# A change to a kernel

A Trainium2 kernel in raw Bass for eight cores. Each change is traced through the code before it is run; then its result is given, and at the end why.

## The inputs

From the reference program:

~~~python
D_MODEL = 2048
BATCH = 4
SEQ = 2048
DEPTH = 1
DEC_BATCH = 128
DEC_SEQ = 8
PAST_LEN = 16384
POOL_WINDOWS = (2, 4, 8, 16)
POOL_MAX = 16
D_POOL = D_MODEL // 2
POOL_GROUP = D_POOL // 4
POOL_OUT_GROUP = D_MODEL // 4
N_HEADS = 8
DK = 128
DV = 256
D_QK = N_HEADS * DK
D_V = N_HEADS * DV
RET_CHUNK = 128
ROPE_BASE = 10000.0
D_FF = 5632
CONV_K = 3
EPS = 1e-6
IN_SPLITS = (D_POOL, D_QK, D_QK, D_V, D_V, D_MODEL, D_MODEL)
N_IN = sum(IN_SPLITS)
def setup_inputs(seed: int = 0) -> dict:
    key = jax.random.key(seed)
    ks = jax.random.split(key, 20)
    f32 = jnp.float32
    nrm = lambda k, s: jax.random.normal(k, s, f32)
    return {
        "x_prompt": nrm(ks[0], (BATCH, SEQ, D_MODEL)),
        "x_sample": nrm(ks[1], (DEC_BATCH, DEC_SEQ, D_MODEL)),
        "state_pool": nrm(ks[2], (DEC_BATCH, POOL_MAX - 1, D_POOL)),
        "state_ret": 0.1 * nrm(ks[3], (DEC_BATCH, N_HEADS, DK, DV)),
        "state_conv": nrm(ks[4], (DEC_BATCH, CONV_K - 1, 2 * D_FF)),
        "g_pre_mix": 1.0 + 0.02 * nrm(ks[5], (D_MODEL,)),
        "w_in": nrm(ks[6], (D_MODEL, N_IN)) * D_MODEL ** -0.5,
        "w_pool": nrm(ks[7], (4, POOL_GROUP, POOL_OUT_GROUP)) * POOL_GROUP ** -0.5,
        "pool_scale": 1.0 + 0.1 * nrm(ks[8], (D_MODEL,)),
        "gn_gain": 1.0 + 0.02 * nrm(ks[9], (D_V,)),
        "w_out": nrm(ks[10], (D_MODEL, D_MODEL)) * D_MODEL ** -0.5,
        "g_post_mix": 1.0 + 0.02 * nrm(ks[11], (D_MODEL,)),
        "g_pre_ffn": 1.0 + 0.02 * nrm(ks[12], (D_MODEL,)),
        "w_up": nrm(ks[13], (D_MODEL, 2 * D_FF)) * D_MODEL ** -0.5,
        "conv_w": nrm(ks[14], (CONV_K, 2 * D_FF)) * CONV_K ** -0.5,
        "conv_b": 0.01 * nrm(ks[15], (2 * D_FF,)),
        "w_down": nrm(ks[16], (D_FF, D_MODEL)) * D_FF ** -0.5,
        "g_post_ffn": 1.0 + 0.02 * nrm(ks[17], (D_MODEL,)),
    }
~~~

## The kernel

This version passes the check below. Parts that the changes do not touch are left out, as marked.

~~~python
from contextlib import ExitStack
import numpy as np
import concourse.bass as bass
import concourse.mybir as mybir
from concourse.bass_utils import run_bass_kernel_spmd
F32 = mybir.dt.float32
BF16 = mybir.dt.bfloat16
AF = mybir.ActivationFunctionType
ALU = mybir.AluOpType
D = 2048
NIN = 11264
DFF = 5632
# ... lines 13 to 16 left out
NJ = 44
# ... lines 18 to 22 left out
LOOP = [9, 0, 1, 2, 3, 4, 5, 6, 7, 8]
NF = 1154
SUB = [(0, 386), (386, 770), (770, 1154)]
# ... lines 26 to 32 left out
    def up(self, key=None, n=1):
        self.count += n
        if key is not None:
            self.value[key] = self.count
        return n
# ... lines 38 to 47 left out
    def wait_ge(self, sem, key):
        self.reach(sem, sem.at(key, self.numbering))
    def wait_own(self, sem):
        self.reach(sem, sem.count)
# ... lines 52 to 61 left out
def hp_steps():
# ... lines 63 to 100 left out
    for fc in range(4):
# ... lines 102 to 108 left out
        for c in range(3):
            steps.append(("a", (fc, c)))
# ... lines 111 to 118 stand in the diff
DOWN_GROUPS = [[[0, 1, 2, 3, 4], [5, 6, 7, 8]], [[0, 1, 2], [3, 4, 5], [6, 7, 8]], [[0, 1, 2], [3, 4, 5], [6, 7, 8]],
               [[0], [1], [2], [3], [4], [5], [6], [7], [8]]]
# ... lines 121 to 124 left out
def build_program():
    nc = bass.Bass("TRN2", target_bir_lowering=False)
    def din(name, shape):
        return nc.dram_tensor(name, list(shape), F32, kind="ExternalInput").ap()
# ... lines 129 to 137 left out
    wqk_in = din("wqk", [4, 2, 128, 4096])
    wv_in = din("wv", [4, 2, 128, 4096])
    wu_in = din("wu", [4, 128, 4096])
    wg_in = din("wg", [4, 12, 128, 2048])
    wp_in = din("wp", [4, 128, 1024])
# ... lines 143 to 153 stand in the diff
    fgd = nc.dram_tensor("fgd", [9, 128, 1536], F32).ap()
    y_main = dout("y_main", [1024, D])
    y_s = dout("y_s", [128, D])
# ... lines 157 to 162 left out
    with es:
        A = {}
        def place(base, limit, *parts):
            o = base
            for name, nbytes in parts:
                A[name] = o
                o += (nbytes + 31) // 32 * 32
            assert o <= limit, (parts[0][0], o, limit)
            return o
        B_HT, B_MT, B_MISC, B_W, B_F, TOTAL = 0, 40960, 77888, 143936, 209472, 212800
        place(B_HT, B_MT, ("hT", 40960))
        place(B_MT, B_MISC, ("mT", 36928))
        place(B_F, TOTAL, ("tab", 2080), ("identb", 256), ("stat", 512), ("gns", 256))
# ... lines 176 to 184 stand in the diff
              ("uo", 1024), ("bands", 2560), ("wpool", 2048), ("qTm", 8192), ("st", 8192), ("Rb", 4096),
              ("kppm", 1024), ("spare", 544))
        place(A["st"], B_W, ("sret", 4 * NF), ("sr", 4 * NF), ("sa", 4 * NF))
        place(B_MISC, B_W, ("bx0", 8192), ("bx1", 8192), ("yg", 8192), ("bb0", 4096), ("bb1", 4096), ("GB", 8192), ("GF", 8192))
# ... lines 189 to 198 left out
        def V(name, nbytes, dt=F32, pat=None, boff=0, **kw):
            o = A[name] + boff
            ap = arena[:, o // 4:(o + nbytes) // 4]
            if dt == BF16:
                ap = ap.bitcast(BF16)
            if pat:
                ap = ap.rearrange(pat, **kw)
            return ap
# ... lines 207 to 212 left out
        def S(name):
            return Sem(es.enter_context(nc.semaphore(name)))
        p_tr, p_k, p_M, p_qk, p_v, p_u, p_R, p_att, p_g, p_out, p_h2, p_up, p_dn = map(S, (
            "p_tr", "p_k", "p_M", "p_qk", "p_v", "p_u", "p_R", "p_att", "p_g", "p_out", "p_h2", "p_up", "p_dn"))
        v_nrm, v_hT, v_rot0, v_M, v_rot, v_st, v_gn, v_uo, v_m, v_b, v_h2, v_cv, v_dn = map(S, (
            "v_nrm", "v_hT", "v_rot0", "v_M", "v_rot", "v_st", "v_gn", "v_uo", "v_m", "v_b", "v_h2", "v_cv", "v_dn"))
# ... lines 219 to 228 stand in the diff
        d_v = [S("d_v%d" % i) for i in range(2)]
        d_g = [S("d_g%d" % i) for i in range(6)]
        d_mask = [S("d_mask%d" % i) for i in range(2)]
        d_st = [S("d_st%d" % i) for i in range(4)]
        d_sto = [S("d_sto%d" % i) for i in range(4)]
# ... lines 234 to 240 left out
        d_dn = [S("d_dn%d" % i) for i in range(16)]
        d_fg = [S("d_fg%d" % i) for i in range(3)]
        d_fx = [S("d_fx%d" % i) for i in range(3)]
        d_dx = [S("d_dx%d" % i) for i in range(2)]
# ... lines 245 to 252 stand in the diff
        mT = V("mT", 36928, BF16, "p (k n) -> p k n", k=16)
        Mw = [V("mT", 8192, BF16, "p (k n) -> p k n", boff=9232 * i, k=16) for i in range(4)]
        Mall = V("mT", 36928, BF16, "p (q n) -> p q n", q=4)
        h2T = V("hT", 37376, BF16, "p (k n) -> p k n", k=16)[:, :, 14:1168]
        tab = V("tab", 2080)
# ... lines 258 to 266 left out
        stat = V("stat", 512)
        gns = [V("gns", 128, boff=128 * i) for i in range(2)]
        WK = [V(("QK", "Vw")[b], 16384, BF16, "p (k n) -> p k n", k=16) for b in range(2)]
        QK = V("QK", 16384, BF16, "p (k n) -> p k n", k=16)
        Vw = V("Vw", 16384, BF16, "p (k n) -> p k n", k=16)
# ... lines 272 to 278 stand in the diff
        cs0 = V("cs0", 3584, F32, "p (t c) -> p t c", t=7)
        cst = V("cs", 5120, F32, "p (t c) -> p t c", t=10)
        xa = [V("xa%d" % i, 4096, BF16) for i in range(2)]
# ... lines 282 to 299 left out
        bands = V("bands", 1024, BF16, "p (b n) -> p b n", b=4)
        bandh = V("bands", 512, BF16, "p (a n) -> p a n", boff=1024, a=2)
# ... lines 302 to 328 left out
        def xsrc(ti):
            if ti == SMP:
                return xs
            return xall[(7 + ti) * 128:(8 + ti) * 128, :]
# ... lines 333 to 336 left out
        def tensor_program(e, w):
# ... lines 338 to 342 left out
            def release(halves, *deps):
                for hf in halves:
# ... lines 345 to 355 stand in the diff
                    ins = e.transpose(out=pv[:, kc * 128:(kc + 1) * 128], in_=src[:, kc * 128:(kc + 1) * 128],
                                      identity=identb)
                ins.then_inc(p_tr.h, p_tr.up(idx))
                release(range(2 * pb, 2 * pb + 4), (v_hT, idx))
            def k_proj(blk, t, half=None):
                bank = (7 * blk + t) % 4
                if half != 1:
                    w.wait_ge(v_hT, t)
                    claim(2 * bank, 2 * bank + 1)
                for kc in range(16) if half is None else range(8 * half, 8 * half + 8):
                    w.wait_ge(d_wk[blk][kc // 8], "all")
# ... lines 367 to 372 left out
            w.wait_ge(d_ident, "all")
# ... lines 374 to 378 left out
            for t in range(1, 7):
                k_proj(0, t)
                if t + 2 <= 6:
# ... lines 382 to 389 stand in the diff
                    claim(2 * bank, 2 * bank + 1)
                    for t in range(7):
                        w.wait_ge(a_kp, (blk, t))
                        ins = e.matmul(PSf(bank), lhsT=htok[t][:, fc * 128:(fc + 1) * 128],
# ... lines 394 to 408 stand in the diff
                            ins = e.matmul(PSf(0), lhsT=hT[:, kc, ti * 128:(ti + 1) * 128], rhs=QK[:, kc, :],
                                           start=(kc == 0), stop=(kc == 15))
                        ins.then_inc(p_qk.h, p_qk.up((hp, n)))
                        release((0, 1), (v_rot, (hp, n)))
                    elif step in ("va", "vb"):
                        if step == "va":
                            claim(2, 3)
                        for kc in range(8) if step == "va" else range(8, 16):
                            w.wait_ge(d_v[kc // 8], hp)
# ... lines 418 to 422 left out
                    elif step == "u":
                        claim(4, 5)
                        w.wait_ge(d_u, hp)
# ... lines 426 to 500 left out
                    elif step == "ot":
# ... lines 502 to 504 left out
                        src = onS if n == 0 else on[n % 2]
# ... lines 506 to 536 left out
                    elif step == "g":
# ... lines 538 to 541 left out
                        c0, c1 = SUB[c]
# ... lines 543 to 550 left out
                    elif step == "a":
# ... lines 552 to 554 left out
                        c0, c1 = SUB[c]
# ... lines 556 to 573 left out
            for t in range(10):
                base = 4 * (t % 2)
                nr = 2 if t == CTX else 128
                c0, c1 = cols_of(t)
# ... lines 578 to 591 left out
            for item in UNITS:
# ... lines 593 to 596 left out
                c0, c1 = SUB[c]
# ... lines 598 to 600 left out
                for t in range(3 * c + 1, 3 * c + 4):
                    w.wait_ge(d_h2[t], "all")
# ... lines 603 to 628 left out
                        p_dn.value[("pc", 11 * nb + 10)] = p_dn.count
        RD = D ** -0.5
# ... lines 631 to 651 stand in the diff
                e.activation(out=xa[0], in_=htok[t], func=AF.Square, scale=RD,
                             accum_out=stat[:, 2 * t:2 * t + 1]).then_inc(a_nrm.h, a_nrm.up(("ss", t)))
            def weigh(blk, t):
                i = 7 * blk + t
                w.wait_ge(v_rot0, ("dt", t))
                w.wait_ge(v_rot0, (blk, t))
                for h in range(4):
# ... lines 659 to 687 stand in the diff
                e.activation(out=b[:, 16:18], in_=b[:, 16:18], func=AF.Sqrt, scale=1.0, bias=0.0).then_inc(
                    a_gn.h, a_gn.up(("sd", hp, n)))
            def normalise(hp, n, half):
                w.wait_ge(v_gn, ("rs", hp, n))
                dst = onS if n == 0 else on[n % 2]
                b = gns[n % 2]
                for h in range(2):
                    e.activation(out=dst[:, h * 256:(h + 1) * 256], in_=PH(half + h), func=AF.Identity,
                                 scale=b[:, 16 + h:17 + h], bias=b[:, 18 + h:19 + h]).then_inc(
                        a_gn.h, a_gn.up((hp, n)))
            for hp in range(4):
                for step, n in HP_STEPS:
                    ti = LOOP[n] if isinstance(n, int) and n < 10 else None
# ... lines 701 to 706 stand in the diff
                    elif step == "R":
                        w.wait_ge(v_st, ("R0", hp))
                        e.copy(out=Rbf, in_=Rf).then_inc(a_st.h, a_st.up(("R0", hp)))
                    elif step == "tr":
                        w.wait_ge(v_rot, (hp, n))
                        dst = kS if n == 0 else kpp[n % 2]
                        for h in range(2):
                            e.activation(out=dst[:, h, :], in_=qk[n % 2][:, 2 + h, :], func=AF.Copy,
                                         scale=zeta[:, is_smp(n), 2 * hp + h:2 * hp + h + 1]).then_inc(
# ... lines 716 to 728 left out
                    elif step == "z":
                        w.wait_ge(p_att, ("z", hp, n))
                        c0, c1 = cols_of(ti)
                        e.copy(out=zT[:, :, c0:c1], in_=PH(6).rearrange("p (c n) -> p c n", c=2)[:, :, 0:c1 - c0]
                               ).then_inc(a_z.h, a_z.up((hp, n)))
                    elif step == "ot":
                        w.wait_ge(p_att, ("ot", hp, n))
                        c0, c1 = cols_of(ti)
                        pv = PH(2 * ot_bank(n)).bitcast(BF16).rearrange("p (c n) -> p c n", c=4)
                        e.copy(out=mT[:, 4 * hp:4 * hp + 4, c0:c1], in_=pv[:, :, 128 - (c1 - c0):128]).then_inc(
                            a_T.h, a_T.up(("ot", hp, n)))
                    elif step == "cast":
                        w.wait_ge(d_st[n % 4], (hp, n))
# ... lines 742 to 744 left out
                    elif step == "g":
                        fc, wh, c = n
                        c0, c1 = SUB[c]
# ... lines 748 to 760 left out
            for t in range(10):
# ... lines 762 to 774 left out
                e.activation(out=bb[t % 2][0:nr, :], in_=ps[0:nr, base * 512:base * 512 + 2048], func=AF.Square,
                             scale=RD, accum_out=sa).then_inc(a_b.h, a_b.up(("ss", t)))
# ... lines 777 to 791 left out
            for item in UNITS:
# ... lines 793 to 796 left out
                c0, c1 = SUB[c]
# ... lines 798 to 815 left out
                else:
                    e.copy(out=uu[:, 770:1026], in_=pb[:, 0:256]).then_inc(a_cv.h, a_cv.up())
                    e.copy(out=uu[:, 1026:1186].rearrange("p (s c) -> p s c", s=16)[:, :, 2:10],
                           in_=pb[:, 256:384].rearrange("p (s c) -> p s c", s=16)).then_inc(a_cv.h, a_cv.up("smp"))
                    e.activation(out=cc[:, 768:1024], in_=pb[:, 0:256], func=AF.Identity, scale=w2, bias=bb_).then_inc(
                        a_cv.h, a_cv.up((un, c)))
                    w.wait_ge(v_cv, ("h", un))
                    w.wait_ge(a_cv, "smp")
                    e.activation(out=cc[:, 1024:1184], in_=uu[:, 1026:1186], func=AF.Identity, scale=w2,
                                 bias=bb_).then_inc(a_cv.h, a_cv.up(("all", un)))
# ... lines 826 to 828 left out
            for nb, groups in enumerate(DOWN_GROUPS):
                k0 = sum(len(g) for gs in DOWN_GROUPS[:nb] for g in gs)
                for t in range(9):
                    bank = (k0 + t) % 8
                    w.wait_ge(p_dn, (nb, t))
                    if nb == 0 and t == 0:
                        w.wait_ge(v_cv, ("act", NJ - 1))
                        w.wait_own(a_cv)
                        w.wait_own(a_gl)
                    w.wait_own(a_dn)
                    e.activation(out=junk, in_=PSf(bank), func=AF.Square, scale=RD,
                                 accum_out=stat[:, 80 + 4 * t + nb:81 + 4 * t + nb]).then_inc(
                        a_dn.h, a_dn.up((nb, t)))
                    if nb == 3:
                        c = 80 + 4 * t
                        w.wait_ge(v_dn, ("sum", t))
                        e.activation(out=stat[:, c + 2:c + 3], in_=stat[:, c:c + 1], func=AF.Sqrt, scale=1.0,
                                     bias=EPS).then_inc(a_dn.h, a_dn.up(("sd", t)))
                        dst = y_s if t == 8 else y_main[t * 128:(t + 1) * 128, :]
                        for q in range(2):
                            cs_ = slice(1024 * q, 1024 * (q + 1))
                            w.wait_ge(v_dn, ("y", t, q))
                            e.dma_start(out=dst[:, cs_], in_=fx[t % 3][:, cs_]).then_inc(
                                d_y[t % 3].h, d_y[t % 3].up(t, 16))
        def vector_program(e, w):
# ... lines 854 to 865 stand in the diff
                w.wait_own(sem)
                e.tensor_tensor(out=V("t1", 2048, F32, "p (g d) -> p g d", g=8),
                                in0=src.rearrange("p (g d) -> p g d", g=8), in1=bc(cs[:, 0:64], 0, 8),
                                op=ALU.mult).then_inc(sem.h, sem.up())
                sv = src.rearrange("p (h d) -> p h d", h=4)
                sinb = bc(cs[:, 64:128], 0, 4)
                e.scalar_tensor_tensor(out=t2[:, :, 0:64], in0=sv[:, :, 64:128], scalar=-1.0, in1=sinb, op0=ALU.mult,
                                       op1=ALU.mult).then_inc(sem.h, sem.up())
                e.tensor_tensor(out=t2[:, :, 64:128], in0=sv[:, :, 0:64], in1=sinb, op=ALU.mult).then_inc(
# ... lines 875 to 883 left out
            def weigh(t):
                ms = stat[:, 2 * t + 1:2 * t + 2]
                w.wait_ge(a_nrm, ("ss", t))
                e.tensor_scalar(out=ms, in0=stat[:, 2 * t:2 * t + 1], scalar1=EPS, scalar2=None,
                                op0=ALU.add).then_inc(v_rot0.h, v_rot0.up())
                w.wait_own(v_rot0)
                e.reciprocal(out=ms, in_=ms).then_inc(v_rot0.h, v_rot0.up())
# ... lines 891 to 899 stand in the diff
            for t in range(7):
                if t + 3 <= 6:
                    evict_x(t + 3)
                rotary0(0, t)
                if t + 1 <= 6:
# ... lines 905 to 925 stand in the diff
                if gn_last[n % 2] is not None:
                    w.wait_ge(a_gn, gn_last[n % 2])
# ... lines 928 to 938 left out
            def scales(hp, n):
# ... lines 940 to 942 left out
                e.reciprocal(out=b[:, 16:18], in_=b[:, 16:18]).then_inc(v_gn.h, v_gn.up())
                w.wait_own(v_gn)
                e.scalar_tensor_tensor(out=b[:, 18:20], in0=mv[:, :, 0], scalar=-1.0, in1=b[:, 16:18], op0=ALU.mult,
                                       op1=ALU.mult).then_inc(v_gn.h, v_gn.up(("rs", hp, n)))
            gn_last = [None, None]
# ... lines 948 to 954 stand in the diff
                for step, n in HP_STEPS:
                    ti = LOOP[n] if isinstance(n, int) and n < 10 else None
                    if step == "qk":
                        w.wait_ge(p_qk, (hp, n))
                        turn(PSf(0), cst[:, n, :], v_rot)
                        if n >= 2:
# ... lines 961 to 966 stand in the diff
                            w.wait_ge(d_np, (hp, 0) if n == 9 else (hp - 1, 9))
                        e.tensor_copy(out=uo, in_=PH(4)).then_inc(v_uo.h, v_uo.up((hp, n)))
                    elif step == "R":
                        w.wait_ge(p_R, hp)
                        if hp > 0:
                            w.wait_ge(d_nr, hp - 1)
# ... lines 973 to 983 left out
                    elif step == "sc":
                        w.wait_ge(p_att, ("sc", hp, n))
                        w.wait_ge(d_mask[hp % 2], hp)
                        e.tensor_tensor(out=STm[n % 2], in0=PH(6).rearrange("p (h n) -> p h n", h=2),
                                        in1=mask[hp % 2][:, is_smp(n)], op=ALU.mult).then_inc(
                            v_st.h, v_st.up(("S", hp, n)))
                    elif step == "o":
# ... lines 991 to 994 left out
                        for h in range(2):
                            e.scalar_tensor_tensor(out=Rf[:, h, :], in0=Rf[:, h, :], scalar=GC_P[2 * hp + h],
                                                   in1=PH(12 + h), op0=ALU.mult, op1=ALU.add).then_inc(
# ... lines 998 to 1017 left out
                    elif step == "g" and n[1] == 0:
                        fc, wh, c = n
                        c0, c1 = SUB[c]
# ... lines 1021 to 1034 left out
                    elif step == "a":
                        fc, c = n
                        c0, c1 = SUB[c]
# ... lines 1038 to 1129 left out
            w.wait_ge(d_gb, "ffn")
            k = 0
            for nb, groups in enumerate(DOWN_GROUPS):
                for t in range(9):
                    bank = k % 8
                    w.wait_ge(a_dn, (nb, t))
                    if nb < 3:
                        if k >= 3:
                            w.wait_ge(d_fg[k % 3], k - 3)
                        e.tensor_tensor(out=fs[k % 3], in0=PSf(bank), in1=GD[:, nb * 512:(nb + 1) * 512],
                                        op=ALU.mult).then_inc(v_dn.h, v_dn.up(("fg", nb, t)))
# ... lines 1141 to 1147 left out
                    e.tensor_tensor(out=f[:, 1536:2048], in0=PSf(bank), in1=GD[:, 1536:2048], op=ALU.mult).then_inc(
                        v_dn.h, v_dn.up(("fg", nb, t)))
                    w.wait_ge(a_dn, (3, t))
# ... lines 1151 to 1155 left out
                    w.wait_ge(a_dn, ("sd", t))
                    e.reciprocal(out=stat[:, c + 2:c + 3], in_=stat[:, c + 2:c + 3]).then_inc(v_dn.h, v_dn.up())
                    w.wait_own(v_dn)
                    w.wait_ge(d_dx[t % 2], t)
                    for q in range(2):
                        cs_ = slice(1024 * q, 1024 * (q + 1))
# ... lines 1162 to 1168 stand in the diff
                              (hp - 1, (i + 6) // 3, (i + 6) % 3, 2))
                e.dma_start(out=flat(G[i % 6]), in_=wg_in[hp, i]).then_inc(d_g[i % 6].h, d_g[i % 6].up((hp, i), 16))
# ... lines 1171 to 1178 left out
            def load_u(hp):
                if hp:
                    w.wait_ge(p_u, (hp - 1, 9))
                e.dma_start(out=flat(Uw), in_=wu_in[hp]).then_inc(d_u.h, d_u.up(hp, 16))
            def load_wo(kc):
# ... lines 1184 to 1191 left out
                e.dma_start(out=WO[:, kc, :], in_=wo_in[kc]).then_inc(d_wo[kc].h, d_wo[kc].up("all", 16))
            e.dma_start(out=identb, in_=ident_in).then_inc(d_ident.h, d_ident.up("all", 16))
# ... lines 1194 to 1196 left out
            def load_ht(t):
                e.dma_start(out=htok[t], in_=xall[t * 128:(t + 1) * 128, :]).then_inc(
# ... lines 1199 to 1202 left out
            load_wk(0, 1)
            for t in range(2, 7):
# ... lines 1205 to 1217 stand in the diff
                e.dma_start(out=bands, in_=bands_in[hp].rearrange("p (b n) -> p b n", b=4)).then_inc(
                    d_band.h, d_band.up(None, 16))
                e.dma_start(out=bandh[0:120], in_=bandh_in[hp].rearrange("p (b n) -> p b n", b=2)).then_inc(
                    d_band.h, d_band.up(None, 16))
                e.dma_start(out=spb[0:120], in_=sp_in[hp]).then_inc(d_band.h, d_band.up(hp, 16))
# ... lines 1223 to 1228 stand in the diff
                    if hp < 3:
                        if i < 2:
# ... lines 1231 to 1241 left out
            def load_up(j):
# ... lines 1243 to 1246 left out
                if j < 5:
                    w.wait_ge(p_out, 9)
                    w.wait_ge(d_h2[9], "all")
# ... lines 1250 to 1263 left out
            for j in range(NJ):
                load_up(j)
# ... lines 1266 to 1283 stand in the diff
                d_mask[0].h, d_mask[0].up(0, 16))
            def load_state(hp, s):
                if hp > 0 and s < 4:
                    w.wait_ge(v_m, ("m", hp - 1, 3))
                if s >= 4:
                    w.wait_ge(d_sto[s % 4], (hp, s - 4))
                e.dma_start(out=Rs[s % 4], in_=sr[s, 2 * hp:2 * hp + 2].rearrange("h d v -> d h v")).then_inc(
                    d_st[s % 4].h, d_st[s % 4].up((hp, s), 16))
            for hp in range(4):
                if hp < 3:
                    if hp > 0:
                        w.wait_ge(v_st, ("S", hp - 1, 9))
                    e.dma_start(out=mask[(hp + 1) % 2],
                                in_=mask_in[hp + 1].rearrange("p (a h n) -> p a h n", a=2, h=2)).then_inc(
                        d_mask[(hp + 1) % 2].h, d_mask[(hp + 1) % 2].up(hp + 1, 16))
                for s in range(4):
                    load_state(hp, s)
                w.wait_ge(v_uo, (hp, 0))
# ... lines 1302 to 1307 stand in the diff
                    if s >= 1 and s + 3 < 16:
                        load_state(hp, s + 3)
# ... lines 1310 to 1316 left out
            def load_bx(t):
# ... lines 1318 to 1322 left out
                e.dma_start(out=bx[t % 2][0:nr, :], in_=xsrc(t)[128 - nr:128, :]).then_inc(
                    d_bx[t % 2].h, d_bx[t % 2].up(t, 16))
            w.wait_ge(v_m, ("m", 3, 3))
            w.wait_ge(d_np, "all")
            w.wait_ge(d_nr, 3)
            load_bx(0)
            e.dma_start(out=GB, in_=gvec[0].partition_broadcast(128)).then_inc(d_gb.h, d_gb.up("mix", 16))
            load_bx(1)
            e.dma_start(out=GF, in_=gvec[2].partition_broadcast(128)).then_inc(d_gf.h, d_gf.up("all", 16))
            for t in range(10):
                if t > 0:
                    w.wait_ge(v_b, ("x1", t))
                    e.dma_start(out=x1d[t - 1], in_=bx[t % 2]).then_inc(d_x1[t % 2].h, d_x1[t % 2].up(t, 16))
                    w.wait_ge(v_b, ("xb", t))
                    c0, c1 = cols_of(t)
                    e.dma_start_transpose(out=h2T[:, :, c0:c1], in_=bb[t % 2]).then_inc(
# ... lines 1339 to 1403 left out
def _tables():
# ... lines 1405 to 1408 left out
    epsd = np.stack([EPS * g[None, :] ** (-2.0 * (r[:, None] + 1)), EPS * g[None, :] ** (-2.0 * (i8[:, None] + 1))],
                    axis=1)
    zeta = np.stack([DK ** -0.5 * g[None, :] ** (127.0 - r[:, None]), DK ** -0.5 * g[None, :] ** (7.0 - i8[:, None])],
                    axis=1)
# ... lines 1413 to 1415 left out
    masks = np.zeros((4, 128, 2, 2, 128), dtype=np.float64)
# ... lines 1417 to 1442 left out
def _cs_table(pos):
    half = DK // 2
    theta = (np.float32(10000.0) ** (-np.arange(half, dtype=np.float32) / np.float32(half))).astype(np.float32)
    ang = pos.astype(np.float32)[:, None] * theta[None, :]
    return np.concatenate([np.cos(ang), np.sin(ang)], axis=1).astype(np.float32)
def _rows_by_partition(w):
    return w.reshape(16, 128, w.shape[1]).transpose(1, 0, 2)
def kernel(x_prompt, x_sample, state_pool, state_ret, state_conv,
           g_pre_mix, w_in, w_pool, pool_scale, gn_gain, w_out, g_post_mix,
           g_pre_ffn, w_up, conv_w, conv_b, w_down, g_post_ffn, _cores=None):
    f32 = np.float32
    A_ = lambda a: np.ascontiguousarray(np.asarray(a, dtype=f32))
# ... lines 1455 to 1476 left out
    wup = np.stack([np.concatenate([wup_[:, :, 128 * j:128 * j + 128], wup_[:, :, DFF + 128 * j:DFF + 128 * j + 128]],
                                   axis=2).reshape(128, 4096) for j in range(NJ)])
    wdn = np.ascontiguousarray(w_down.reshape(11, 4, 128, 4, 512).transpose(3, 0, 2, 1, 4)).reshape(4, 11, 128, 2048)
    consts, masks = _tables()
    col16 = lambda a: A_(a).reshape(16, 128).T
    cw = A_(conv_w).reshape(3, 88, 128)
    cb_ = A_(conv_b).reshape(1, 88, 128)
# ... lines 1484 to 1490 stand in the diff
    band_cache = {}
    for c in cores:
        b, half = c // 2, c % 2
        if half == 1:
            xall = x_prompt[b]
            pos_all = np.arange(2048)
        else:
# ... lines 1498 to 1505 stand in the diff
        spc = state_pool[16 * c:16 * c + 16]
        scc = state_conv[16 * c:16 * c + 16].reshape(32, 88, 128).transpose(2, 1, 0)
        in_maps.append({
            "xall": np.ascontiguousarray(xall),
            "xs": np.ascontiguousarray(x_sample[16 * c:16 * c + 16].reshape(128, D)),
            "sp": np.ascontiguousarray(spc.reshape(2, 120, 4, 256).transpose(2, 1, 0, 3)),
            "spraw": np.ascontiguousarray(spc),
# ... lines 1513 to 1519 stand in the diff
        return res
    R = res.results
    y_prompt = np.zeros((4, 2048, D), f32)
    y_sample = np.zeros((128, 8, D), f32)
# ... lines 1524 to 1542 left out
~~~

## The check

Each version is built for the chip and then run in the instruction-level simulator with its race detector on. The run must end, and the outputs must be finite and agree with the reference within bounds. A version can fail by a data race, a semaphore race, a deadlock, NaN or inf, wrong values, a read of memory that it has not written, or a refusal by the build. The simulator fills memory that was never written with NaN and refuses most reads of bytes that still belong to an earlier tile.

## Change 1, to the kernel above

~~~diff
--- before.py
+++ after.py
@@ -111,8 +111,9 @@
         steps.append(("m", fc))
     return steps
 HP_STEPS = hp_steps()
-TA_AFTER_K = {4: 0, 6: 1}
-TA_AFTER_M = {1: 2, 3: 3, 5: 4, 7: 5, 9: 6, 11: 7, 13: 8, 14: 9}
+SQUARE_AT = {2: 8, 7: 9, 12: 10}
+SCALE_AT = {3: 8, 8: 9, 13: 10}
+TRANSPOSE_AHEAD_OF = {0: 11, 1: 12, 4: 13, 7: 14, 10: 15, 13: 16}
 UNITS = [(0, 0), (0, 1), (1, 0), (1, 1), (2, 0), (2, 1), (0, 2), (1, 2), (2, 2)]
 UNITS += [(u, c) for u in range(3, 2 * NJ) for c in range(3)]
 UP_BANKS = [0, 1, 2, 3, 6, 7, 4, 5]
@@ -143,11 +144,11 @@
     wo_in = din("wo", [16, 128, 2048])
     wup_in = din("wup", [NJ, 128, 4096])
     wdn_in = din("wdn", [4, 11, 128, 2048])
-    gvec = din("gvec", [3, D])
+    gvec = din("gvec", [4, D])
     tab_in = din("tab", [128, 520])
     ident_in = din("ident", [128, 128])
     mask_in = din("masks", [4, 128, 512])
-    cs_in = din("cs", [17, 128, 128])
+    cs_in = din("cs", [128, 17 * 128])
     bands_in = din("bands", [4, 128, 512])
     bandh_in = din("bandh", [4, 120, 256])
     x1d = nc.dram_tensor("x1d", [9, 128, D], F32).ap()
@@ -176,9 +177,9 @@
         place(B_W, B_F, ("QK", 16384), ("Vw", 16384), ("Uw", 8192), ("G", 6 * 4096))
         place(B_W, B_F, ("WO", 65536))
         place(B_MT, B_MISC, ("hT0", 28672), ("tk0", 2048), ("tk1", 2048), ("tk2", 2048))
-        place(A["G"], B_F, ("x0", 8192), ("x1", 8192), ("x2", 8192))
+        place(A["G"], B_F, ("x0", 8192), ("GX", 8192), ("xa0", 4096), ("xa1", 4096))
         place(B_MISC, B_W, ("t1", 2048), ("t2", 2048), ("cs", 5120), ("htok", 28672), ("kp", 14336), ("cs0", 3584),
-              ("xa0", 4096), ("xa1", 4096), ("dt2", 224))
+              ("dt2", 224))
         place(A["htok"], B_W, ("mask0", 2048), ("mask1", 2048), ("u", 5120), ("zT", 4640), ("Rf", 2048), ("Rbf", 1024),
               ("qk0", 1024), ("qk1", 1024), ("qkT0", 1024), ("qkT1", 1024), ("v0", 1024), ("v1", 1024), ("vS", 1024),
               ("STm0", 512), ("STm1", 512), ("kpp0", 512), ("kpp1", 512), ("kS", 512), ("on0", 1024), ("on1", 1024),
@@ -219,10 +220,12 @@
         a_nrm, a_kp, a_M, a_v, a_u, a_kpp, a_T, a_st, a_gn, a_z, a_cast, a_sg, a_b, a_cv, a_gl, a_dn = map(S, (
             "a_nrm", "a_kp", "a_M", "a_v", "a_u", "a_kpp", "a_T", "a_st", "a_gn", "a_z", "a_cast", "a_sg", "a_b", "a_cv",
             "a_gl", "a_dn"))
-        d_tab, d_ident, d_cs0, d_cs, d_band, d_wpool, d_u, d_nr, d_np, d_sc0, d_sc, d_nc, d_misc, d_gb = map(S, (
-            "d_tab", "d_ident", "d_cs0", "d_cs", "d_band", "d_wpool", "d_u", "d_nr", "d_np", "d_sc0", "d_sc", "d_nc", "d_misc",
+        d_gt, d_tab, d_ident, d_cs0, d_cs, d_band, d_wpool, d_u, d_nr, d_np, d_sc0, d_sc, d_nc, d_misc, d_gb = map(S, (
+            "d_gt", "d_tab", "d_ident", "d_cs0", "d_cs", "d_band", "d_wpool", "d_u", "d_nr", "d_np", "d_sc0", "d_sc", "d_nc", "d_misc",
             "d_gb"))
-        d_x = [S("d_x%d" % i) for i in range(3)]
+        d_x = S("d_x")
+        d_xt = [S("d_xt%d" % i) for i in range(2)]
+        d_gx = S("d_gx")
         d_ht = [S("d_ht%d" % i) for i in range(7)]
         d_wk = [[S("d_wk%d_%d" % (b, h)) for h in range(2)] for b in range(2)]
         d_qk = [S("d_qk%d" % i) for i in range(2)]
@@ -245,8 +248,8 @@
         d_y = [S("d_y%d" % i) for i in range(3)]
         every = ([p_tr, p_k, p_M, p_qk, p_v, p_u, p_R, p_att, p_g, p_out, p_h2, p_up, p_dn, v_nrm, v_hT, v_rot0, v_M,
                   v_rot, v_st, v_gn, v_uo, v_m, v_b, v_h2, v_cv, v_dn, a_nrm, a_kp, a_M, a_v, a_u, a_kpp, a_T, a_st, a_gn,
-                  a_z, a_cast, a_sg, a_b, a_cv, a_gl, a_dn, d_tab, d_ident, d_cs0, d_cs, d_band, d_wpool, d_u, d_nr,
-                  d_np, d_sc0, d_sc, d_nc, d_misc, d_gb] + d_x + d_ht + d_wk[0] + d_wk[1] + d_qk + d_v + d_g + d_mask + d_st + d_sto
+                  a_z, a_cast, a_sg, a_b, a_cv, a_gl, a_dn, d_gt, d_tab, d_ident, d_cs0, d_cs, d_band, d_wpool, d_u, d_nr,
+                  d_np, d_sc0, d_sc, d_nc, d_misc, d_gb] + [d_x] + d_xt + [d_gx] + d_ht + d_wk[0] + d_wk[1] + d_qk + d_v + d_g + d_mask + d_st + d_sto
                  + d_wo + d_h2 + [d_gf] + d_bx + d_x1 + d_ut + d_up + d_dn + d_fg + d_fx + d_dx + d_y)
         hT = V("hT", 40960, BF16, "p (k n) -> p k n", k=16)
         hT0 = V("hT0", 28672, BF16, "p (k n) -> p k n", k=16)
@@ -272,7 +275,8 @@
         Uw = V("Uw", 8192, BF16, "p (k n) -> p k n", k=16)
         G = [V("G", 4096, BF16, "p (k n) -> p k n", boff=4096 * i, k=16) for i in range(6)]
         WO = V("WO", 65536, BF16, "p (k n) -> p k n", k=16)
-        xf = [V("x%d" % i, 8192) for i in range(3)]
+        xf = V("x0", 8192)
+        GX = V("GX", 8192)
         htok = [V("htok", 4096, BF16, boff=4096 * i) for i in range(7)]
         kp = [V("kp", 2048, BF16, boff=2048 * i) for i in range(7)]
         dt2 = V("dt2", 224, F32, "p (t h) -> p t h", t=7)
@@ -345,11 +349,8 @@
                     freed[hf] = deps
             def transpose_x(idx):
                 pb = 4 + 2 * (idx % 2)
-                src = htok[idx] if idx < 7 else xa[idx % 2]
-                if idx < 7:
-                    w.wait_ge(d_ht[idx], "all")
-                else:
-                    w.wait_ge(a_nrm, ("h", idx))
+                src = htok[idx]
+                w.wait_ge(d_ht[idx], "all")
                 claim(*range(2 * pb, 2 * pb + 4))
                 pv = PSb(pb, 2)
                 for kc in range(16):
@@ -382,8 +383,6 @@
                     transpose_x(t + 2)
             for t in range(7):
                 k_proj(1, t)
-                if t in TA_AFTER_K:
-                    transpose_x(7 + TA_AFTER_K[t])
             for fc in range(16):
                 for blk in range(2):
                     bank = 2 * (fc % 2) + blk
@@ -394,15 +393,13 @@
                                        rhs=kp[t][:, blk * 512:(blk + 1) * 512], start=(t == 0), stop=(t == 6))
                     ins.then_inc(p_M.h, p_M.up((fc, blk)))
                     release((2 * bank, 2 * bank + 1), (a_M, fc) if blk == 0 else (v_M, fc))
-                if fc in TA_AFTER_M:
-                    transpose_x(7 + TA_AFTER_M[fc])
             rbf_key = None
             gate = 0
             for hp in range(4):
                 for step, n in HP_STEPS:
                     ti = LOOP[n] if isinstance(n, int) and n < 10 else None
                     if step == "qk":
-                        w.wait_ge(v_hT, 7 + n)
+                        w.wait_ge(d_xt[n % 2], n)
                         claim(0, 1)
                         for kc in range(16):
                             w.wait_ge(d_qk[kc // 8], hp)
@@ -631,21 +628,15 @@
         def scalar_program(e, w):
             def norm_a(idx):
                 dst = xa[idx % 2]
-                w.wait_ge(d_x[idx % 3], idx)
+                w.wait_ge(d_x, idx)
                 if idx >= 9:
-                    w.wait_ge(p_tr, idx - 2)
+                    w.wait_ge(d_xt[(idx - 9) % 2], idx - 9)
                 w.wait_own(a_nrm)
-                e.activation(out=dst, in_=xf[idx % 3], func=AF.Square, scale=RD,
+                e.activation(out=dst, in_=xf, func=AF.Square, scale=RD,
                              accum_out=stat[:, 2 * idx:2 * idx + 1]).then_inc(a_nrm.h, a_nrm.up())
                 w.wait_own(a_nrm)
                 e.activation(out=stat[:, 2 * idx + 1:2 * idx + 2], in_=stat[:, 2 * idx:2 * idx + 1], func=AF.Sqrt,
                              scale=1.0, bias=EPS).then_inc(a_nrm.h, a_nrm.up(("sd", idx)))
-            def norm_b(idx):
-                dst = xa[idx % 2]
-                w.wait_ge(v_nrm, idx)
-                w.wait_own(a_nrm)
-                e.activation(out=dst, in_=xf[idx % 3], func=AF.Copy, scale=stat[:, 2 * idx + 1:2 * idx + 2]).then_inc(
-                    a_nrm.h, a_nrm.up(("h", idx)))
             def square(t):
                 w.wait_ge(d_ht[t], "all")
                 w.wait_own(a_nrm)
@@ -659,29 +650,24 @@
                     e.activation(out=kp[t][:, blk * 512 + h * 128:blk * 512 + h * 128 + 128], in_=tk[i % 3][:, h, :],
                                  func=AF.Copy, scale=dt2[:, t, 4 * blk + h:4 * blk + h + 1]).then_inc(
                         a_kp.h, a_kp.up((blk, t)))
-            w.wait_ge(d_tab, "all")
             square(0)
             square(1)
+            w.wait_ge(d_tab, "all")
             for t in range(7):
                 if t + 2 < 7:
                     square(t + 2)
                 weigh(0, t)
             for t in range(7):
-                if t in (0, 2, 4):
-                    norm_a(7 + t // 2)
                 weigh(1, t)
-                if t in (1, 3, 5):
-                    norm_b(7 + t // 2)
-            norm_a(10)
-            norm_b(10)
+                if t == 3:
+                    norm_a(7)
             for fc in range(16):
                 w.wait_ge(p_M, (fc, 0))
                 e.activation(out=Mall[:, 0:2, fc * 256:(fc + 1) * 256],
                              in_=PSf(2 * (fc % 2)).rearrange("p (q n) -> p q n", q=2), func=AF.Copy,
                              scale=gT[:, 0, fc:fc + 1]).then_inc(a_M.h, a_M.up(fc))
-                if fc in TA_AFTER_M and TA_AFTER_M[fc] + 2 < 10:
-                    norm_a(9 + TA_AFTER_M[fc])
-                    norm_b(9 + TA_AFTER_M[fc])
+                if fc in SQUARE_AT:
+                    norm_a(SQUARE_AT[fc])
             def deviation(hp, n):
                 b = gns[n % 2]
                 w.wait_ge(v_gn, ("var", hp, n))
@@ -701,6 +687,8 @@
                     if step == "vb":
                         w.wait_ge(p_v, (hp, n))
                         e.copy(out=vS if n == 0 else vb[n % 2], in_=PSf(1)).then_inc(a_v.h, a_v.up((hp, n)))
+                        if hp == 0 and n <= 5:
+                            norm_a(11 + n)
                     elif step == "u":
                         w.wait_ge(p_u, (hp, n))
                         e.copy(out=u[ti], in_=PH(4)).then_inc(a_u.h, a_u.up((hp, n)))
@@ -854,12 +842,16 @@
             def root(idx):
                 rs = stat[:, 2 * idx + 1:2 * idx + 2]
                 w.wait_ge(a_nrm, ("sd", idx))
-                e.reciprocal(out=rs, in_=rs).then_inc(v_nrm.h, v_nrm.up(idx))
+                e.reciprocal(out=rs, in_=rs).then_inc(v_nrm.h, v_nrm.up())
+                w.wait_own(v_nrm)
+                w.wait_ge(d_gx, "all")
+                e.scalar_tensor_tensor(out=xa[idx % 2], in0=xf, scalar=rs, in1=GX, op0=ALU.mult,
+                                       op1=ALU.mult).then_inc(v_nrm.h, v_nrm.up(idx))
             def evict_x(idx):
                 pb = 4 + 2 * (idx % 2)
-                c0 = (idx if idx < 7 else LOOP[idx - 7]) * 128
+                c0 = idx * 128
                 w.wait_ge(p_tr, idx)
-                e.tensor_tensor(out=(hT0 if idx < 7 else hT)[:, :, c0:c0 + 128],
+                e.tensor_tensor(out=hT0[:, :, c0:c0 + 128],
                                 in0=PSb(pb, 2).rearrange("p (k n) -> p k n", k=16), in1=bc(gT[:, 0, :], 1, 128),
                                 op=ALU.mult).then_inc(v_hT.h, v_hT.up(idx))
             def turn(src, cs, sem):
@@ -891,9 +883,10 @@
                 w.wait_own(v_rot0)
                 e.tensor_scalar(out=dt2[:, t, :], in0=dtab[:, t, :], scalar1=ms, scalar2=None, op0=ALU.mult).then_inc(
                     v_rot0.h, v_rot0.up(("dt", t)))
-            w.wait_ge(d_tab, "all")
+            w.wait_ge(d_gt, "all")
             evict_x(0)
             evict_x(1)
+            w.wait_ge(d_tab, "all")
             weigh(0)
             evict_x(2)
             w.wait_ge(d_cs0, "all")
@@ -905,21 +898,16 @@
                     weigh(t + 1)
             for t in range(7):
                 rotary0(1, t)
-                if t in (1, 3, 5):
-                    root(7 + t // 2)
-                if t in TA_AFTER_K:
-                    evict_x(7 + TA_AFTER_K[t])
-            root(10)
+                if t == 4:
+                    root(7)
             for fc in range(16):
                 w.wait_ge(p_M, (fc, 1))
                 e.tensor_scalar(out=Mall[:, 2:4, fc * 256:(fc + 1) * 256],
                                 in0=PSf(2 * (fc % 2) + 1).rearrange("p (q n) -> p q n", q=2),
                                 scalar1=gT[:, 0, fc:fc + 1], scalar2=None, op0=ALU.mult).then_inc(
                     v_M.h, v_M.up(fc))
-                if fc in TA_AFTER_M:
-                    evict_x(7 + TA_AFTER_M[fc])
-                    if TA_AFTER_M[fc] + 2 < 10:
-                        root(9 + TA_AFTER_M[fc])
+                if fc in SCALE_AT:
+                    root(SCALE_AT[fc])
             def stats(hp, n, key, half):
                 b = gns[n % 2]
                 w.wait_ge(p_att, key)
@@ -948,7 +936,6 @@
             w.wait_ge(p_M, (15, 1))
             w.wait_own(v_M)
             w.wait_own(v_hT)
-            w.wait_ge(p_tr, 16)
             e.memset(qTm, 0.0).then_inc(v_st.h, v_st.up("zero"))
             w.wait_ge(d_cs, "all")
             for hp in range(4):
@@ -961,6 +948,8 @@
                             w.wait_ge(a_kpp, (hp, n - 2))
                         e.tensor_tensor(out=qk[n % 2], in0=t1, in1=t2, op=ALU.add).then_inc(
                             v_rot.h, v_rot.up((hp, n)))
+                        if hp == 0 and 1 <= n <= 6:
+                            root(10 + n)
                     elif step == "u" and n in (0, 9):
                         w.wait_ge(a_u, (hp, n))
                         if (hp, n) != (0, 0):
@@ -1162,7 +1151,14 @@
                         e.scalar_tensor_tensor(out=f[:, cs_], in0=f[:, cs_], scalar=stat[:, c + 2:c + 3],
                                                in1=dx[t % 2][:, cs_], op0=ALU.mult, op1=ALU.add).then_inc(
                             v_dn.h, v_dn.up(("y", t, q)))
+        def load_x_on(e, w):
+            def load_x(idx):
+                if idx >= 8:
+                    w.wait_ge(v_nrm, idx - 1)
+                e.dma_start(out=xf, in_=xsrc(LOOP[idx - 7])).then_inc(d_x.h, d_x.up(idx, 16))
+            return load_x
         def gpsimd_program(e, w):
+            load_x = load_x_on(e, w)
             def gates(hp, i):
                 if hp > 0 or i >= 6:
                     w.wait_ge(p_g, (hp, (i - 6) // 3, (i - 6) % 3, 2) if i >= 6 else
@@ -1205,13 +1201,12 @@
                 load_ht(t)
             load_wk(1, 0)
             load_wk(1, 1)
-            load_u(0)
             load_qk(0, 0)
             load_qk(0, 1)
+            load_u(0)
             load_v(0, 0)
             load_v(0, 1)
             w.wait_ge(p_M, (15, 1))
-            w.wait_ge(a_nrm, ("h", 16))
             for hp in range(4):
                 if hp > 0:
                     w.wait_ge(p_att, ("z", hp - 1, 9))
@@ -1223,6 +1218,12 @@
                 if hp > 0:
                     w.wait_ge(p_g, (hp - 1, 3, 3, 2))
                 e.dma_start(out=flat(wpool), in_=wp_in[hp]).then_inc(d_wpool.h, d_wpool.up(hp, 16))
+                if hp == 0:
+                    for idx in range(11, 17):
+                        load_x(idx)
+                    w.wait_ge(v_nrm, 16)
+                    w.wait_ge(d_xt[0], 8)
+                    w.wait_ge(d_xt[1], 9)
                 for i in range(6):
                     gates(hp, i)
                 for i in range(6):
@@ -1266,18 +1267,26 @@
             for i in range(44):
                 load_down(i)
         def sync_program(e, w):
-            def load_x(idx):
-                if idx >= 10:
-                    w.wait_ge(a_nrm, ("h", idx - 3))
-                e.dma_start(out=xf[idx % 3], in_=xsrc(LOOP[idx - 7])).then_inc(d_x[idx % 3].h, d_x[idx % 3].up(idx, 16))
-            e.dma_start(out=tab, in_=tab_in).then_inc(d_tab.h, d_tab.up("all", 16))
-            e.dma_start(out=cs0, in_=cs_in[0:7].rearrange("t p c -> p t c")).then_inc(d_cs0.h, d_cs0.up("all", 16))
-            w.wait_ge(d_ht[4], "all")
-            e.dma_start(out=cst[:, 0, :], in_=cs_in[16]).then_inc(d_cs.h, d_cs.up(None, 16))
-            e.dma_start(out=cst[:, 1:10, :], in_=cs_in[7:16].rearrange("t p c -> p t c")).then_inc(
+            load_x = load_x_on(e, w)
+            def transpose_x(idx):
+                w.wait_ge(v_nrm, idx)
+                c0 = LOOP[idx - 7] * 128
+                e.dma_start_transpose(out=hT[:, :, c0:c0 + 128], in_=xa[idx % 2]).then_inc(
+                    d_xt[(idx - 7) % 2].h, d_xt[(idx - 7) % 2].up(idx - 7, 16))
+            e.dma_start(out=tab[:, 0:32], in_=tab_in[:, 0:32]).then_inc(d_gt.h, d_gt.up("all", 16))
+            w.wait_ge(d_ht[0], "all")
+            e.dma_start(out=tab[:, 32:520], in_=tab_in[:, 32:520]).then_inc(d_tab.h, d_tab.up("all", 16))
+            e.dma_start(out=cs0, in_=cs_in[:, 0:896].rearrange("p (t c) -> p t c", t=7)).then_inc(
+                d_cs0.h, d_cs0.up("all", 16))
+            w.wait_ge(d_wk[1][0], "all")
+            load_x(7)
+            e.dma_start(out=GX, in_=gvec[3].partition_broadcast(128)).then_inc(d_gx.h, d_gx.up("all", 16))
+            e.dma_start(out=cst, in_=cs_in[:, 896:2176].rearrange("p (t c) -> p t c", t=10)).then_inc(
                 d_cs.h, d_cs.up("all", 16))
-            for idx in range(7, 17):
-                load_x(idx)
+            for idx in range(7, 11):
+                if idx > 7:
+                    load_x(idx)
+                transpose_x(idx)
             e.dma_start(out=np_s[:, 0:7, :], in_=spraw[:, 8:15, :]).then_inc(d_misc.h, d_misc.up("all", 16))
             w.wait_ge(p_M, (15, 1))
             e.dma_start(out=mask[0], in_=mask_in[0].rearrange("p (a h n) -> p a h n", a=2, h=2)).then_inc(
@@ -1302,6 +1311,8 @@
                 e.dma_start(out=np_s[:, 7:15, hp * 256:(hp + 1) * 256], in_=uo).then_inc(
                     d_np.h, d_np.up((hp, 0), 16))
                 for s in range(16):
+                    if hp == 0 and s in TRANSPOSE_AHEAD_OF:
+                        transpose_x(TRANSPOSE_AHEAD_OF[s])
                     w.wait_ge(v_st, ("Rs", hp, s))
                     e.dma_start(out=nr_s[s, 2 * hp:2 * hp + 2].rearrange("h d v -> d h v"), in_=Rs[s % 4]).then_inc(
                         d_sto[s % 4].h, d_sto[s % 4].up((hp, s), 16))
@@ -1484,7 +1495,7 @@
     convtab = np.concatenate([cw, cb_], axis=0).transpose(2, 1, 0).reshape(128, 352)
     tab = np.ascontiguousarray(np.concatenate(
         [col16(g_pre_mix), col16(g_pre_ffn), col16(gn_gain), col16(pool_scale), consts, convtab], axis=1))
-    gvec = np.stack([A_(g_post_mix), A_(g_post_ffn), A_(g_pre_ffn)], axis=0)
+    gvec = np.stack([A_(g_post_mix), A_(g_post_ffn), A_(g_pre_ffn), A_(g_pre_mix)], axis=0)
     ident = np.eye(128, dtype=f32)
     cores = list(range(NCORES)) if _cores is None else list(_cores)
     in_maps = []
@@ -1498,8 +1509,8 @@
             xall = np.concatenate([np.zeros((1024, D), f32), x_prompt[b, :1024]], axis=0)
             pos_all = np.arange(2048) - 1024
         pos_all = np.maximum(pos_all, 0)
-        cs = np.stack([_cs_table(pos_all[t * 128:(t + 1) * 128]) for t in range(16)]
-                      + [_cs_table(16384 + (np.arange(128) % 8))], axis=0)
+        cs = [_cs_table(pos_all[t * 128:(t + 1) * 128]) for t in range(16)]
+        cs = np.concatenate(cs[:7] + [_cs_table(16384 + (np.arange(128) % 8))] + cs[7:], axis=1)
         if half not in band_cache:
             band_cache[half] = _bands(half * 1024)
         bands, bandh = band_cache[half]
@@ -1513,7 +1524,7 @@
             "sr": np.ascontiguousarray(state_ret[16 * c:16 * c + 16]),
             "sc": np.ascontiguousarray(np.concatenate([scc, np.zeros((128, 88, 2), f32)], axis=2)),
             "wk": wk, "wqk": wqk, "wv": wv, "wu": wu, "wg": wg, "wp": wp, "wo": wo, "wup": wup, "wdn": wdn,
-            "gvec": gvec, "tab": tab, "ident": ident, "masks": masks, "cs": cs, "bands": bands, "bandh": bandh,
+            "gvec": gvec, "tab": tab, "ident": ident, "masks": masks, "cs": np.ascontiguousarray(cs), "bands": bands, "bandh": bandh,
         })
     res = run_bass_kernel_spmd(nc, in_maps, core_ids=list(range(len(cores))))
     if _cores is not None:
~~~

### Trace

1. Hunks in order.
 - The `TA_AFTER_*` tables become `SQUARE_AT`, `SCALE_AT`, `TRANSPOSE_AHEAD_OF`.
 - `gvec` grows to 4 rows, and `cs` becomes [128, 2176].
 - x1 and x2 go. `GX`, `xa0`, `xa1` join `x0` over the `G` bytes.
 - Semaphores: `d_gt`, `d_gx`, `d_xt[2]` are new, and `d_x` becomes one semaphore.
 - Tensor: transposes 7..16 go, and `qk` waits `d_xt`.
 - Scalar: `norm_b` goes and the squares are re-placed.
 - Vector: `root` now writes `xa`, evictions 7..16 go, and the `p_tr` 16 wait goes.
 - Gpsimd: loads 11..16 and new waits before `gates`.
 - Sync: DMA transposes, split `tab` load, new `cs` slices.
 - Host: `gvec` and `cs` are packed to match.

2. Space: 8192+8192+4096+4096 = 24576 = 6*4096, exactly `G`. x0 covers G0-1, GX covers G2-3, xa0 is G4, xa1 is G5. WK uses QK and Vw, so `square(t)` writing `xa[0]` early touches no weights. In MISC, xa leaves and dt2 moves down. The overlay from `htok` is unchanged.

3. Can `gates(0, i)` overwrite live bytes? Gpsimd first waits `v_nrm` 16 (xf and GX last read), `d_xt[0]` 8 and `d_xt[1]` 9 (xa last read). The even tiles 0..8 are on `d_xt[0]`, the odd on `d_xt[1]`. Closed.

4. `xa` reuse. `norm_a(9)` writes xa[1] and waits `d_xt[0]`, 0, the transpose of idx 7 from xa[1]. `norm_a(10)` waits `d_xt[1]`, 1, idx 8 from xa[0]. `norm_a(16)` waits `d_xt[1]`, 7, idx 14 from xa[0]. Parities agree. `norm_a(8)` follows the `square` junk writes through `w.wait_own(a_nrm)`.

5. `xf` has one slot. `load_x(idx)` waits `v_nrm` idx-1. That increment comes from the `scalar_tensor_tensor`, which itself waited for the scalar's `("sd", idx)`, so both readers are done. `root` puts `w.wait_own(v_nrm)` between the reciprocal and the use of `rs`, as the Trainium skill's VectorE page requires for a same-engine read of a statistic. GX is guarded by `d_gx`.

6. Operands. `scalar_tensor_tensor` takes fp32 SBUF inputs, a [128,1] scalar and a bf16 output, which is legal. `dma_start_transpose` is issued from SP, bf16, to SBUF, 128 partitions, column starts at multiples of 256 bytes. The Trainium skill's DMA page asks for HWDGE, 2-byte data and 32-byte alignment, so it fits. All printed transposes are on SP, one stream.

7. Tile readiness on the tensor engine: `qk` n waits `d_xt[n % 2]`, n. Increments for n and n+2 on one semaphore do not mix: transpose n+2 waits `v_nrm` 9+n, behind `norm_a(9+n)`, which waited for the full count of n. Other hT readers follow `qk` of their tile if the omitted step order has it so, as the old single wait also needed.

8. Data. Host `cs` is tiles 0..6, sample, 7..15. Columns 0:896 give cs0, and 896:2176 give ten tiles with the sample first, matching `LOOP`. `gvec[3]` is `g_pre_mix`. The gain is applied once, in `root`, since eviction with gT now covers only idx 0..6. Mall's gT scaling belongs to raw `htok`, untouched.

9. Split `tab`: columns 0:32 hold the two 16-column gains, used by eviction after `d_gt`. The scalar waits only `d_tab` before reading gT at fc 0. Its `p_M` wait follows `v_hT`, whose writer waited `d_gt`, so it is ordered.

10. Removed waits. `p_tr` 16 stood before the `qTm` memset and `a_nrm` ("h",16) before the bands; transposes 7..16 on the tensor engine and `norm_b`, which gave these counts, are gone, and xa is no longer in MISC. The remaining old bytes (htok, kp, cs0, dt2) are all consumed before `p_M` (15,1), which both engines still wait for.

11. Early trips. Scalar: after `weigh(1,3)`, `norm_a(7)`. Vector: after `rotary0(1,4)`, `root(7)`. Sync: load 7, GX, cst, transpose 7 (v_nrm 7), load 8. At fc 2 `norm_a(8)`; at fc 3 `root(8)`, needing `p_M` (3,1), whose banks need only `a_M` 1 and `v_M` 1. At fc 7 `norm_a(9)` needs load 9, behind `v_nrm` 8: given. At fc 12 `norm_a(10)`, at fc 13 `root(10)`. No cycle.

12. Head loop, hp 0. Vector `qk` n does `root(10+n)`, fed by the scalar at `vb` n-1. `norm_a(13)` needs transpose 11 at s=0, after `v_uo` (0,0). `norm_a(14)` needs transpose 12 at s=1, hence Rs 0 before vector `qk` 4. `norm_a(15)` needs Rs 0..3 before `qk` 5, and `norm_a(16)` Rs 0..6 before `qk` 6. Tiles 8 and 9 need Rs 9 and Rs 12 before their `qk`. Whether `hp_steps` places them so lies in the omitted lines 63 to 100. The table's pace of three states a step is consistent with such a placement, but that is not proof.

13. Does `d_x` survive two issuers? Physically its increments are a chain: load 11 waits `v_nrm` 10, after loads 7..10 were consumed. Values should be 16 for idx 7 up to 160 for idx 16. `up` counts in the order the programs are walked. If the gpsimd program is numbered before the sync one, idx 11 gets 16 and idx 7 gets 112, and `norm_a(7)` would wait for ever. The walking order is in the omitted lines 1339 to 1403, so this stays an unproved risk.

14. Weighing: no printed line breaks memory order, values or operand rules. Two deadlock routes rest on omitted lines: the numbering of `d_x`, and the placing of Rs steps against `qk`. The riskiest new access is the gate load over x0, GX and xa, closed by `w.wait_ge(d_xt[1], 9)` with its two neighbours. The forecast leans to a pass, with deadlock as the main alternative.

Verdict before the run: it passes the check (chance of passing: 60 in 100).

### Result

The version deadlocked.

~~~text
DeadlockException: Deadlock detected!
simulate(): machine quiescent with 5 timeline(s) still parked — deadlock:
  Core 0: DVE waits for ACT, ACT waits for PL, PL waits for PE, PE waits for DVE.
  Core 0: DVE is stuck at I-16941 (EventSemaphore, just before kernel.py:845): a_nrm (Sem126) is 7 and must be >= 9. ACT I-13982 (Activation, kernel.py:635) would add 1, but comes 2 instructions after I-13980, where ACT is stuck; 19 more instructions would add to it.
  Core 0: ACT is stuck at I-13980 (EventSemaphore, just before kernel.py:635): d_x (Sem157) is 16 and must be >= 112. PL I-20050 (DMACopy, kernel.py:1158) would add 16, but comes 6 instructions after I-20044, where PL is stuck; 8 more instructions would add to it.
  Core 0: PL is stuck at I-20044 (EventSemaphore, just before kernel.py:1213): p_M (Sem102) is 0 and must be >= 32. PE I-425 (Matmult, kernel.py:392) would add 1, but comes 14 instructions after I-411, where PE is stuck; 31 more instructions would add to it.
  Core 0: PE is stuck at I-411 (EventSemaphore, just before kernel.py:392): v_rot0 (Sem115) is 69 and must be >= 73. DVE I-16948 (TensorTensor, kernel.py:859) would add 1, but comes 7 instructions after I-16941, where DVE is stuck; 7 more instructions would add to it.
  Core 0: SP is stuck at I-20374 (EventSemaphore, just before kernel.py:1274): v_nrm (Sem113) is 0 and must be >= 2. DVE I-16942 (Reciprocal, kernel.py:845) would add 1, but comes 1 instruction after I-16941, where DVE is stuck; 19 more instructions would add to it.
~~~

## Trying a fix

Step 13 of the trace already found this fault. The message confirms its inverted numbering: ACT, in `norm_a(7)`, sees `d_x` at 16 and needs 112, six gpsimd loads (96) plus 16. The repair gives each issuer its own count; merging `d_gx` into the sync count keeps the semaphore total.

~~~diff
--- before.py
+++ after.py
@@ -224,7 +224,6 @@
             "d_gt", "d_tab", "d_ident", "d_cs0", "d_cs", "d_band", "d_wpool", "d_u", "d_nr", "d_np", "d_sc0", "d_sc", "d_nc", "d_misc",
             "d_gb"))
-        d_x = S("d_x")
+        d_x = [S("d_x%d" % i) for i in range(2)]
         d_xt = [S("d_xt%d" % i) for i in range(2)]
-        d_gx = S("d_gx")
         d_ht = [S("d_ht%d" % i) for i in range(7)]
         d_wk = [[S("d_wk%d_%d" % (b, h)) for h in range(2)] for b in range(2)]
@@ -250,5 +249,5 @@
                   v_rot, v_st, v_gn, v_uo, v_m, v_b, v_h2, v_cv, v_dn, a_nrm, a_kp, a_M, a_v, a_u, a_kpp, a_T, a_st, a_gn,
                   a_z, a_cast, a_sg, a_b, a_cv, a_gl, a_dn, d_gt, d_tab, d_ident, d_cs0, d_cs, d_band, d_wpool, d_u, d_nr,
-                  d_np, d_sc0, d_sc, d_nc, d_misc, d_gb] + [d_x] + d_xt + [d_gx] + d_ht + d_wk[0] + d_wk[1] + d_qk + d_v + d_g + d_mask + d_st + d_sto
+                  d_np, d_sc0, d_sc, d_nc, d_misc, d_gb] + d_x + d_xt + d_ht + d_wk[0] + d_wk[1] + d_qk + d_v + d_g + d_mask + d_st + d_sto
                  + d_wo + d_h2 + [d_gf] + d_bx + d_x1 + d_ut + d_up + d_dn + d_fg + d_fx + d_dx + d_y)
         hT = V("hT", 40960, BF16, "p (k n) -> p k n", k=16)
@@ -629,5 +628,5 @@
             def norm_a(idx):
                 dst = xa[idx % 2]
-                w.wait_ge(d_x, idx)
+                w.wait_ge(d_x[idx >= 11], idx)
                 if idx >= 9:
                     w.wait_ge(d_xt[(idx - 9) % 2], idx - 9)
@@ -845,5 +844,4 @@
                 e.reciprocal(out=rs, in_=rs).then_inc(v_nrm.h, v_nrm.up())
                 w.wait_own(v_nrm)
-                w.wait_ge(d_gx, "all")
                 e.scalar_tensor_tensor(out=xa[idx % 2], in0=xf, scalar=rs, in1=GX, op0=ALU.mult,
                                        op1=ALU.mult).then_inc(v_nrm.h, v_nrm.up(idx))
@@ -1156,5 +1154,6 @@
                 if idx >= 8:
                     w.wait_ge(v_nrm, idx - 1)
-                e.dma_start(out=xf, in_=xsrc(LOOP[idx - 7])).then_inc(d_x.h, d_x.up(idx, 16))
+                sem = d_x[idx >= 11]
+                e.dma_start(out=xf, in_=xsrc(LOOP[idx - 7])).then_inc(sem.h, sem.up(idx, 16))
             return load_x
         def gpsimd_program(e, w):
@@ -1280,6 +1279,6 @@
                 d_cs0.h, d_cs0.up("all", 16))
             w.wait_ge(d_wk[1][0], "all")
+            e.dma_start(out=GX, in_=gvec[3].partition_broadcast(128)).then_inc(d_x[0].h, d_x[0].up(None, 16))
             load_x(7)
-            e.dma_start(out=GX, in_=gvec[3].partition_broadcast(128)).then_inc(d_gx.h, d_gx.up("all", 16))
             e.dma_start(out=cst, in_=cs_in[:, 896:2176].rearrange("p (t c) -> p t c", t=10)).then_inc(
                 d_cs.h, d_cs.up("all", 16))
~~~

Sync numbers GX 16 and loads 7 to 10 as 32 to 80; gpsimd numbers loads 11 to 16 as 16 to 96. `norm_a(7)` waits for both first DMAs in full, and `root` follows it through `a_nrm`, so GX is ordered. The semaphore total stays the same. The main risk is the one the deadlock hid: whether the left-out steps place each Rs ahead of the `qk` that depends on it. Chance of passing: 80 in 100.

The patched version passed the check.

The run confirms that the deadlock is gone with one count per issuer, and that the left-out placing of the Rs steps, the forecast's main risk, does not deadlock. The patched version was not run on a chip. The patch cures the fault. Moving GX into `d_x[0]` is no part of the cure and was not tested alone; it only keeps the number of semaphores the same. Its price is that `norm_a(7)`, which does not read GX, now waits for it. Keeping `d_gx` in `root` would avoid that at the cost of one more semaphore, and the printed lines do not show whether one more would fit.

## Why change 1 failed

The rule comes from the kernel's own `up`: a key's value is the running count at the moment its program is numbered, not when the DMA runs. The wait needs all the increments numbered up to that key, whichever DMAs bring them. Here the key of load 7 counts the six gpsimd loads 11 to 16, and none of them can be issued until load 7 has been consumed, so the wait can never be met. Before the change, sync alone issued loads 7 to 16, so on each of the three `d_x` semaphores the numbering order was the issue order.

A chip would hang too (not run): the wait value is part of the program, and the Trainium skill's page on debugging hangs names unsatisfiable semaphore waits as a cause.

The trace in hindsight. Step 13 found the place and even the value, but left it as "an unproved risk", and the forecast stayed a pass. The printed definitions stand in the order tensor, scalar, vector, gpsimd, sync, which made gpsimd before sync the likelier walk. The keys could be right only if sync came first.

Step 11 is false in its "No cycle." It ran `norm_a(7)` as if its key meant the first load's count, without numbering `d_x` first. Its own chain stops at that instruction.

Step 12's worry, the Rs steps against `qk`, is unchanged in the patched version. That version passed, so it was no deadlock in the simulator.

To carry over. When a change lets two engines' programs issue increments on one semaphore whose wait values come from a running count taken while the programs are numbered, compare the numbering order with the run-time order before accepting any wait on it.
